# Retention score blocks: joint low/high query matmul and a two-engine evacuation of the scores

A Trainium2 kernel in raw Bass, reviewed for correctness before it was run.

## The reference

~~~python
import jax, jax.numpy as jnp
from jax import lax
import numpy as np
D_MODEL = 1024
BATCH = 1
SEQ = 512
DEPTH = 2
DEC_BATCH = 8
DEC_SEQ = 8
PAST_LEN = 4096
PAGE_SIZE = 128
N_META = 16
RET_HEADS = 4
RET_DK = 256
RET_DV = 512
RET_QK = RET_HEADS * RET_DK
RET_V = RET_HEADS * RET_DV
CHUNK = 128
ROPE_BASE = 10000.0
LRU_WIDTH = 1536
LRU_BLOCKS = 16
LRU_BLOCK = LRU_WIDTH // LRU_BLOCKS
CONV_W = 4
LRU_C = 8.0
EPS = 1e-6
SPLIT_IDX = (RET_QK,
             2 * RET_QK,
             2 * RET_QK + RET_V,
             2 * RET_QK + 2 * RET_V,
             2 * RET_QK + 2 * RET_V + LRU_WIDTH,
             2 * RET_QK + 2 * RET_V + 2 * LRU_WIDTH,
             2 * RET_QK + 2 * RET_V + 2 * LRU_WIDTH + D_MODEL)
IN_COLS = 2 * RET_QK + 2 * RET_V + 2 * LRU_WIDTH + 2 * D_MODEL
kernel_name = "hybrid_retention_rglru_meta_step"
def rmsnorm(x, g):
    xf = x.astype(jnp.float32)
    y = xf * lax.rsqrt(jnp.mean(xf * xf, axis=-1, keepdims=True) + EPS)
    return (y * g.astype(jnp.float32)).astype(x.dtype)
def rope(x, pos):
    half = x.shape[-1] // 2
    inv = ROPE_BASE ** (-jnp.arange(half, dtype=jnp.float32) / half)
    ang = pos.astype(jnp.float32)[:, None] * inv[None, :]
    cos = jnp.cos(ang)[None, :, None, :]
    sin = jnp.sin(ang)[None, :, None, :]
    xf = x.astype(jnp.float32)
    x1, x2 = xf[..., :half], xf[..., half:]
    return jnp.concatenate([x1 * cos - x2 * sin, x2 * cos + x1 * sin], axis=-1)
def retention_log_gamma():
    return jnp.log1p(-(2.0 ** (-5.0 - jnp.arange(RET_HEADS, dtype=jnp.float32))))
def retention_chunk(q, k, v, S, log_g):
    L = q.shape[1]
    idx = jnp.arange(L, dtype=jnp.float32)
    diff = idx[:, None] - idx[None, :]
    decay = jnp.where((diff >= 0)[None], jnp.exp(log_g[:, None, None] * jnp.maximum(diff, 0.0)[None]), 0.0)
    scores = jnp.einsum('blhd,bmhd->bhlm', q, k) * decay[None]
    inner = jnp.einsum('bhlm,bmhe->blhe', scores, v)
    cross_decay = jnp.exp(log_g[None, :] * (idx[:, None] + 1.0))
    cross = jnp.einsum('blhd,bhde->blhe', q, S) * cross_decay[None, :, :, None]
    state_decay = jnp.exp(log_g[None, :] * (L - 1.0 - idx)[:, None])
    S_new = jnp.exp(log_g * L)[None, :, None, None] * S + jnp.einsum(
        'blhd,blhe->bhde', k * state_decay[None, :, :, None], v)
    return inner + cross, S_new
def retention_prompt(q, k, v, log_g):
    B = q.shape[0]
    S0 = jnp.zeros((B, RET_HEADS, RET_DK, RET_DV), jnp.float32)
    o_meta, S = retention_chunk(q[:, :N_META], k[:, :N_META], v[:, :N_META], S0, log_g)
    def to_chunks(t):
        t = t[:, N_META:]
        n = t.shape[1] // CHUNK
        return t.reshape((B, n, CHUNK) + t.shape[2:]).swapaxes(0, 1)
    def body(S_c, qkv):
        qc, kc, vc = qkv
        o, S_n = retention_chunk(qc, kc, vc, S_c, log_g)
        return S_n, o
    S, o = lax.scan(body, S, (to_chunks(q), to_chunks(k), to_chunks(v)))
    o = o.swapaxes(0, 1).reshape(B, -1, RET_HEADS, RET_DV)
    return jnp.concatenate([o_meta, o], axis=1), S
def group_norm(o, g):
    mu = jnp.mean(o, axis=-1, keepdims=True)
    var = jnp.mean(jnp.square(o - mu), axis=-1, keepdims=True)
    y = (o - mu) * lax.rsqrt(var + EPS)
    B, L = o.shape[0], o.shape[1]
    return y.reshape(B, L, RET_V) * g.astype(jnp.float32)
def causal_conv(xb, buf, w, b):
    L = xb.shape[1]
    xp = jnp.concatenate([buf.astype(xb.dtype), xb], axis=1)
    y = b + sum(xp[:, j:j + L] * w[j] for j in range(CONV_W))
    return y, xp[:, -(CONV_W - 1):]
def rglru(xc, h0, w_r, b_r, w_i, b_i, lam):
    B, L, W = xc.shape
    xf = xc.astype(jnp.float32)
    xblk = xf.reshape(B, L, LRU_BLOCKS, LRU_BLOCK)
    r = jax.nn.sigmoid(jnp.einsum('blnc,ncd->blnd', xblk, w_r.astype(jnp.float32)).reshape(B, L, W) + b_r.astype(jnp.float32))
    i = jax.nn.sigmoid(jnp.einsum('blnc,ncd->blnd', xblk, w_i.astype(jnp.float32)).reshape(B, L, W) + b_i.astype(jnp.float32))
    log_a = -LRU_C * r * jax.nn.softplus(-lam.astype(jnp.float32))
    a = jnp.exp(log_a)
    bterm = jnp.sqrt(-jnp.expm1(2.0 * log_a)) * (i * xf)
    bterm = bterm.at[:, 0].add(a[:, 0] * h0.astype(jnp.float32))
    def comb(left, right):
        a1, b1 = left
        a2, b2 = right
        return a1 * a2, a2 * b1 + b2
    _, h = lax.associative_scan(comb, (a, bterm), axis=1)
    return h, h[:, -1]
def mixer_layer(x, pos, S0, conv_buf, h0, is_prompt, ln_g, w_in, cw, cb, w_r, b_r, w_i, b_i, lam, gn_g, w_a, w_b, w_o):
    B, L, _ = x.shape
    xn = rmsnorm(x, ln_g)
    proj = xn @ w_in
    q, k, v, z_a, x_b, z_b, g_a, g_b = jnp.split(proj, SPLIT_IDX, axis=-1)
    q = rope(q.reshape(B, L, RET_HEADS, RET_DK), pos)
    k = rope(k.reshape(B, L, RET_HEADS, RET_DK), pos) * (RET_DK ** -0.5)
    v = v.reshape(B, L, RET_HEADS, RET_DV).astype(jnp.float32)
    log_g = retention_log_gamma()
    if is_prompt:
        ret, S_new = retention_prompt(q, k, v, log_g)
    else:
        ret, S_new = retention_chunk(q, k, v, S0.astype(jnp.float32), log_g)
    o_a = group_norm(ret, gn_g).astype(x.dtype) * jax.nn.silu(z_a)
    xc, conv_new = causal_conv(x_b, conv_buf, cw, cb)
    h, h_last = rglru(xc, h0, w_r, b_r, w_i, b_i, lam)
    o_b = h.astype(x.dtype) * jax.nn.silu(z_b)
    merged = jax.nn.sigmoid(g_a) * (o_a @ w_a) + jax.nn.sigmoid(g_b) * (o_b @ w_b)
    return x + merged @ w_o, S_new, conv_new, h_last
def setup_inputs(seed: int = 0) -> dict:
    key = jax.random.key(seed)
    ks = jax.random.split(key, 24)
    f32 = jnp.float32
    a0 = jax.random.uniform(ks[12], (DEPTH, LRU_WIDTH), f32, 0.9, 0.999)
    return {
        "x_prompt": jax.random.normal(ks[0], (BATCH, SEQ, D_MODEL), f32),
        "x_sample": jax.random.normal(ks[1], (DEC_BATCH, DEC_SEQ, D_MODEL), f32),
        "state_ret": 0.3 * jax.random.normal(ks[2], (DEPTH, DEC_BATCH, RET_HEADS, RET_DK, RET_DV), f32),
        "state_conv": jax.random.normal(ks[3], (DEPTH, DEC_BATCH, CONV_W - 1, LRU_WIDTH), f32),
        "state_rglru": 0.5 * jax.random.normal(ks[4], (DEPTH, DEC_BATCH, LRU_WIDTH), f32),
        "meta_tokens": jax.random.normal(ks[5], (N_META, D_MODEL), f32),
        "ln_gain": 1.0 + 0.02 * jax.random.normal(ks[6], (DEPTH, D_MODEL), f32),
        "w_in": jax.random.normal(ks[7], (DEPTH, D_MODEL, IN_COLS), f32) * D_MODEL ** -0.5,
        "conv_w": jax.random.normal(ks[8], (DEPTH, CONV_W, LRU_WIDTH), f32) * CONV_W ** -0.5,
        "conv_b": 0.01 * jax.random.normal(ks[9], (DEPTH, LRU_WIDTH), f32),
        "w_r": jax.random.normal(ks[10], (DEPTH, LRU_BLOCKS, LRU_BLOCK, LRU_BLOCK), f32) * LRU_BLOCK ** -0.5,
        "b_r": 0.01 * jax.random.normal(ks[11], (DEPTH, LRU_WIDTH), f32),
        "w_i": jax.random.normal(ks[13], (DEPTH, LRU_BLOCKS, LRU_BLOCK, LRU_BLOCK), f32) * LRU_BLOCK ** -0.5,
        "b_i": 0.01 * jax.random.normal(ks[14], (DEPTH, LRU_WIDTH), f32),
        "lru_lambda": jnp.log(a0) - jnp.log1p(-a0),
        "gn_gain": 1.0 + 0.02 * jax.random.normal(ks[15], (DEPTH, RET_V), f32),
        "w_a": jax.random.normal(ks[16], (DEPTH, RET_V, D_MODEL), f32) * RET_V ** -0.5,
        "w_b": jax.random.normal(ks[17], (DEPTH, LRU_WIDTH, D_MODEL), f32) * LRU_WIDTH ** -0.5,
        "w_o": jax.random.normal(ks[18], (DEPTH, D_MODEL, D_MODEL), f32) * D_MODEL ** -0.5,
        "final_gain": 1.0 + 0.02 * jax.random.normal(ks[19], (D_MODEL,), f32),
    }
def reference(x_prompt, x_sample, state_ret, state_conv, state_rglru, meta_tokens, ln_gain, w_in, conv_w, conv_b,
              w_r, b_r, w_i, b_i, lru_lambda, gn_gain, w_a, w_b, w_o, final_gain):
    B = x_prompt.shape[0]
    meta = jnp.broadcast_to(meta_tokens.astype(x_prompt.dtype)[None], (B, N_META, D_MODEL))
    xp = jnp.concatenate([meta, x_prompt], axis=1)
    pos_p = jnp.arange(xp.shape[1], dtype=jnp.int32)
    xs = x_sample
    pos_s = PAST_LEN + jnp.arange(xs.shape[1], dtype=jnp.int32)
    ret_p, conv_p, h_p, ret_s, conv_s, h_s = [], [], [], [], [], []
    for l in range(DEPTH):
        params = (ln_gain[l], w_in[l], conv_w[l], conv_b[l], w_r[l], b_r[l], w_i[l], b_i[l], lru_lambda[l],
                  gn_gain[l], w_a[l], w_b[l], w_o[l])
        xp, S_pl, c_pl, h_pl = mixer_layer(
            xp, pos_p, None, jnp.zeros((B, CONV_W - 1, LRU_WIDTH), xp.dtype),
            jnp.zeros((B, LRU_WIDTH), jnp.float32), True, *params)
        xs, S_sl, c_sl, h_sl = mixer_layer(
            xs, pos_s, state_ret[l], state_conv[l], state_rglru[l], False, *params)
        ret_p.append(S_pl); conv_p.append(c_pl); h_p.append(h_pl)
        ret_s.append(S_sl); conv_s.append(c_sl); h_s.append(h_sl)
    y_prompt = rmsnorm(xp, final_gain)[:, N_META:]
    y_sample = rmsnorm(xs, final_gain)
    return (y_prompt, y_sample,
            jnp.stack(ret_p), jnp.stack(conv_p), jnp.stack(h_p),
            jnp.stack(ret_s), jnp.stack(conv_s), jnp.stack(h_s))
_drawn_inputs = setup_inputs
def setup_inputs(seed=0):
    import zlib
    import numpy as np
    out = dict(_drawn_inputs(seed))
    spreads = {}
    factors = {'b_r': 23.056, 'b_i': 8.0, 'gn_gain': 6.314, 'final_gain': 8.029}
    for name, (base, spread) in spreads.items():
        noise = np.random.default_rng([zlib.crc32(name.encode()), seed]).standard_normal(out[name].shape)
        drawn = base * np.exp(spread * noise) if base else spread * noise
        out[name] = __import__('jax').numpy.asarray(drawn.astype(out[name].dtype))
    for name, factor in factors.items():
        out[name] = (out[name] * factor).astype(out[name].dtype)
    return out
~~~

## The kernel before

This version passed the check below.

Parts that the change does not touch are left out, as marked.

~~~python
import concourse.bass as bass
from concourse import mybir
from contextlib import ExitStack
import numpy as np
D_MODEL, DEPTH, SEQ, N_META = 1024, 2, 512, 16
DEC_BATCH, DEC_SEQ, PAST_LEN = 8, 8, 4096
HEADS, DK, DV = 4, 256, 512
LRU, LRU_BLOCK, CONV_W, LRU_C = 1536, 96, 4, 8.0
EPS, ROPE_BASE = 1e-6, 10000.0
P = 128
TP = N_META + SEQ
TS = DEC_BATCH * DEC_SEQ
T = TP + TS
HALF = T // 2
HALVES = ((0, HALF), (HALF, T))
KT = D_MODEL // P
LT = LRU // P
GROUPS = 4
TB = 5
TAIL = T - 4 * P
TAILP = TP - 4 * P
BLK = [P, P, P, P, TAIL]
RING = 4
AHEAD = 3
S_RING = 4
PAIRS = ((0, 0), (0, 1), (1, 0), (1, 1), (1, 2), (2, 1), (2, 2))
GATE_ROWS = (((0, 0, 96),), ((0, 96, 128), (1, 0, 64)), ((1, 64, 128), (2, 0, 32)), ((2, 0, 128),))
GATE_RECTS = ((1, 0, 96, 128, 96, 128), (1, 2, 96, 128, 0, 64), (1, 1, 0, 64, 96, 128), (1, 3, 0, 64, 0, 64),
              (2, 3, 64, 128, 64, 128), (2, 5, 64, 128, 0, 32), (2, 4, 0, 32, 64, 128), (2, 6, 0, 32, 0, 32),
              (0, 0, 0, 128, 0, 128), (3, 6, 0, 128, 0, 128))
SCORE_JOBS = (((0, 0, 256, 0),), ((1, 0, P, 0), (2, 0, P, P)), ((3, 0, P, 0), (4, 0, TAIL, P)))
INNER = (((0, 0),), ((0, P), (1, 2 * P)), ((2, 3 * P),), ((3, 4 * P),))
STAGES = ((0, 1), (2,), (3,))
LATE = 2 * P
KEY_BLOCKS = ((0, 1), (2, 3), (4,))
STACK = 4
QUAD = 32
PAIRED = 2
GROWS = 4
GREW = 2 * PAIRED + 2 * STACK
ORDER = (0, 2, 5, 7, 1, 3, 4, 6)
RAW = 4
VALUE_ORDER = (4, 0, 1, 2, 3)
LOADS = ((0, 1), (1, 2), (2, 4), (4, 6), (6, 8))
WARM = 10
def cut(l):
    first = N_META if l == DEPTH - 1 else 0
    return ((first, (first + T) // 2), ((first + T) // 2, T))
def cut_of_norm(n):
# ... lines 50 to 54 left out
PARTS = len(pieces(0))
SC_TAIL = 5 * P
SC_W = SC_TAIL + P
ROWS = 32
XPAD = TP + 3 + DEC_BATCH * (DEC_SEQ + 3)
C_COS, C_SIN = 0, T
C_D4 = 2 * T
C_KD = C_D4 + HEADS * TAIL
C_GQ = C_KD + HEADS * TB
C_G8 = C_GQ + HEADS * DEC_SEQ
C_ID = C_G8 + HEADS
C_W = C_ID + P
L_LN, L_GN = 0, KT
L_CW = L_GN + HEADS * 4
L_CB = L_CW + LT * CONV_W
L_BR = L_CB + LT
L_BI = L_BR + LT
L_LAM = L_BI + LT
L_CST = L_LAM + LT
L_H0 = L_CST + LT * DEC_BATCH * 3
L_W = L_H0 + LT * DEC_BATCH
SEQS = 1 + DEC_BATCH
def constants():
# ... lines 78 to 81 left out
    pos = np.concatenate([np.arange(TP), np.tile(PAST_LEN + np.arange(DEC_SEQ), DEC_BATCH)]).astype(np.float32)
# ... lines 83 to 166 left out
UNITS = DEPTH * UNITS_LAYER
def trunk(nc, x_in, w_units, gate_w, packs, final_gain, consts, decay, state_ret,
          y_out, ret_p, ret_s, conv_out, h_out):
    f32, f32r = mybir.dt.float32, mybir.dt.float32r
    ALU, ACT = mybir.AluOpType, mybir.ActivationFunctionType
    MUL, ADD, SUB = ALU.mult, ALU.add, ALU.subtract
    ds = bass.ds
    ctx = ExitStack()
    with ctx:
        top = [nc.sbuf_base]
        def keep(name, shape, dt=f32):
            at = (top[0] + 31) // 32 * 32
            top[0] = at + int(np.prod(shape[1:])) * 4
            return nc.alloc_sbuf_tensor_at(name, shape, dt, offset=at)
        def alias(name, of_offset, shape, dt=f32):
            return nc.alloc_sbuf_tensor_at(name, shape, dt, offset=of_offset)
        xn_hi, xn_lo = keep("xn_hi", [P, KT, T], f32r), keep("xn_lo", [P, KT, T], f32r)
# ... lines 184 to 206 left out
                at = (at + 31) // 32 * 32
                out[name] = (at, nc.alloc_sbuf_tensor_at(name, shape, dt, offset=at))
                at += int(np.prod(shape[1:])) * 4
            assert at <= nc.sbuf_usable_end, (at, nc.sbuf_usable_end)
            return out
        R = place([("qk", [P, 4, T], f32), ("qk_hi", [P, 4, T], f32r), ("vo", [P, TB * 512], f32),
                   ("vtok_lo", [P, TB, DV], f32r), ("vtok_hi", [P, TB, DV], f32r),
                   ("ktok", [P, TB, DK], f32), ("ktok_hi", [P, TB, DK], f32r),
                   ("kst", [P, 2, DK], f32r), ("vst", [P, 2, DV], f32r), ("kst3", [P, DK], f32r),
                   ("sc", [P, SC_W], f32), ("sc_hi", [P, SC_W], f32r),
                   ("qt", [P, 2, TP - LATE], f32),
                   ("qt_hi", [P, 2, TP - LATE], f32r), ("stats", [P, TB, 6], f32), ("mv", [P, TB, 2], f32),
                   ("rstd_gn", [P, TB], f32),
                   ("zz", [P, 4, T], f32), ("qz", [P, 2, DEC_BATCH * QUAD], f32), ("S", [P, S_RING, 2, DV], f32)], region)
        qk, qk_hi, vo, vtok_lo, vtok_hi, ktok, ktok_hi, kst, vst, kst3, sc, sc_hi, zz, qz, S = (
            R[n][1] for n in ("qk", "qk_hi", "vo", "vtok_lo", "vtok_hi", "ktok", "ktok_hi", "kst", "vst", "kst3",
                              "sc", "sc_hi", "zz", "qz", "S"))
        qk_lo = alias("qk_lo", R["qk"][0], [P, 4, T], f32r)
        ktok_lo = alias("ktok_lo", R["ktok"][0], [P, TB, DK], f32r)
        sc_lo = alias("sc_lo", R["sc"][0], [P, SC_W], f32r)
        oa = alias("oa", R["qk"][0], [P, 4, T])
        oa_lo = alias("oa_lo", R["qk"][0], [P, 4, T], f32r)
        oa_hi = alias("oa_hi", R["qk_hi"][0], [P, 4, T], f32r)
        rot = alias("rot", R["zz"][0], [P, 2, T])
        so_far = []
        for stage, n in enumerate(("qk", "qk_hi")):
            so_far.append((alias(f"sofar_hi{stage}", R[n][0], [P, 2, DV], f32r),
                           alias(f"sofar_lo{stage}", R[n][0] + 2 * DV * 4, [P, 2, DV], f32r)))
        so_far.append(so_far[0])
        assert 4 * DV <= 4 * T
        Sp = alias("Sp", R["sc"][0], [P, 2, DV])
        assert 2 * DV <= 2 * SC_W
        qt, qt_hi = R["qt"][1], R["qt_hi"][1]
        qt_lo = alias("qt_lo", R["qt"][0], [P, 2, TP - LATE], f32r)
        stats, mv, rstd_gn = R["stats"][1], R["mv"][1], R["rstd_gn"][1]
        vst3 = alias("vst3", R["vo"][0] + 4 * DV * 4, [P, DV], f32r)
        o_tok = vo[:, :].rearrange("p (j e) -> p j e", j=TB)
# ... lines 244 to 276 left out
        x_scr = nc.dram_tensor("x_scr", [DEPTH - 1, P, KT * T], f32, kind="Internal").ap()
        k_scr = nc.dram_tensor("k_scr", [TAIL // 8, STACK, 8, DK], f32, kind="Internal").ap()
        v_scr = nc.dram_tensor("v_scr", [TAIL // 8, STACK, 8, DV], f32, kind="Internal").ap()
        pair = [ctx.enter_context(nc.psum_tensor(f"bank{i}", [P, 2 * 512], f32)) for i in range(RING // 2)]
        pair += [ctx.enter_context(nc.psum_tensor(n, [P, 2 * 512], f32)) for n in ("sums", "last")]
# ... lines 282 to 288 left out
        def sem(name):
            return ctx.enter_context(nc.semaphore(name))
# ... lines 291 to 293 left out
        bank_free = [sem(f"bank_free{i}") for i in range(RING)]
        const_in, trig_in, ones_ready, x_ready, x_stored, x_again = (sem(n) for n in (
            "const_in", "trig_in", "ones_ready", "x_ready", "x_stored", "x_again"))
        gain_in = sem("gain_in")
        xgh_ready, xg_ready = sem("xgh_ready"), sem("xg_ready")
        x_init = [sem(f"x_init{i}") for i in range(len(LOADS))]
        first_in, first_hi_ready, first_lo_ready, eps_ready = (sem(n) for n in (
            "first_in", "first_hi_ready", "first_lo_ready", "eps_ready"))
        sq_ready, sqs_ready, sum_ready, std_ready, xnf_ready, xnh_ready, xn_ready = (sem(n) for n in (
            "sq_ready", "sqs_ready", "sum_ready", "std_ready", "xnf_ready", "xnh_ready", "xn_ready"))
        lam_ready, lamexp_ready, par_ready = sem("lam_ready"), sem("lamexp_ready"), sem("par_ready")
        oapl_ready = sem("oapl_ready")
        qz_clear = sem("qz_clear")
        lp_in, dec_in, qk_ready = sem("lp_in"), sem("dec_in"), sem("qk_ready")
        qkh_ready, qkl_ready, kt_full, kt_free, kt_ready, kth_ready = (sem(n) for n in (
            "qkh_ready", "qkl_ready", "kt_full", "kt_free", "kt_ready", "kth_ready"))
        vth_ready, scm_ready, sch_ready, zero_ready, rest_ready, scr_in, st_in = (sem(n) for n in (
            "vth_ready", "scm_ready", "sch_ready", "zero_ready", "rest_ready", "scr_in", "st_in"))
        vscr_in = sem("vscr_in")
        v_tail_full, v_tail_ready = sem("v_tail_full"), sem("v_tail_ready")
        zt_ready, ktok_ready, vtok_ready, sc_ready = (sem(n) for n in (
            "zt_ready", "ktok_ready", "vtok_ready", "sc_ready"))
        oraw_ready, o_last_full, var_ready, rsd_ready, on_ready = (sem(n) for n in (
            "oraw_ready", "o_last_full", "var_ready", "rsd_ready", "on_ready"))
        s_in = [sem(f"s_in{i}") for i in range(S_RING)]
        s_out = [sem(f"s_out{i}") for i in range(S_RING)]
        s_upd, sp_ready, sp_out = sem("s_upd"), sem("sp_ready"), sem("sp_out")
        spx_hi, spx_lo, tail_full, state_full = sem("spx_hi"), sem("spx_lo"), sem("tail_full"), sem("state_full")
        grown_full, grown_free = sem("grown_full"), sem("grown_free")
        oa_ready, oah_ready, oal_ready, r_done, ret_stored = (sem(n) for n in (
            "oa_ready", "oah_ready", "oal_ready", "r_done", "ret_stored"))
        gwh_ready, gwl_ready, xch_ready, xcl_ready = (sem(n) for n in (
            "gwh_ready", "gwl_ready", "xch_ready", "xcl_ready"))
        gw_free, gw_in = sem("gw_free"), [sem("gw_in0"), sem("gw_in1")]
        xb_ready, xc_ready, zlt_ready, i_ready, at_ready, sqrt_ready, ob_ready = (sem(n) for n in (
            "xb_ready", "xc_ready", "zlt_ready", "i_ready", "at_ready", "sqrt_ready", "ob_ready"))
        gate_free, mix_in = sem("gate_free"), [sem("mix_in0"), sem("mix_in1")]
# ... lines 331 to 343 left out
        def psum_of(ph, name):
            return bank[PH[ph].index[name] % RING]
        def freed(ph, name):
            return bank_free[PH[ph].index[name] % RING]
        def wait_bank(eng, ph, l, it, name):
# ... lines 349 to 352 left out
        GROUP = [4] + [KT] * DEPTH
        NORM_AT = {1: (0, 1), 2: (2, 3), 3: (4, 5), 4: (6,), 5: (7,)}
# ... lines 355 to 383 left out
        def _(sp):
# ... lines 385 to 403 left out
            sp.wait_ge(zero_ready, 1)
            sp.dma_start(k_scr[:, 3], kst3[0:TAIL, :].bitcast(f32)).then_inc(scr_in, 16)
            for n in range(2):
                sp.dma_start(v_scr[:, 3, :, n * DK:n * DK + DK], kst3[0:TAIL, :].bitcast(f32)).then_inc(vscr_in, 16)
            def key_rows(hh):
                sp.wait_ge(ktok_ready, hh + 1)
                if hh:
                    sp.wait_ge(st_in, hh * 64)
                for n, src in enumerate((ktok_hi, ktok_lo, ktok_hi)):
                    sp.dma_start(k_scr[:, n], src[0:TAIL, 4, :].bitcast(f32)).then_inc(scr_in, 16)
            def key_stack(hh):
                if hh % HEADS == 0:
# ... lines 416 to 420 left out
            def value_rows(hh):
                sp.wait_ge(vth_ready, hh * TB + 1)
                for n in range(2):
                    sp.dma_start(v_scr[:, n], vtok_hi[0:TAIL, 4, :].bitcast(f32)).then_inc(vscr_in, 16)
                sp.wait_ge(v_tail_ready, hh + 1)
                sp.dma_start(v_scr[:, 2], vtok_lo[0:TAIL, 4, :].bitcast(f32)).then_inc(vscr_in, 16)
            def value_stack(hh):
                sp.wait_ge(vscr_in, 32 + hh * 48 + 48)
                sp.dma_start(vst[:, :, :].bitcast(f32), stacked(v_scr)).then_inc(st_in, 16)
                sp.dma_start(vst3[0:STACK * TAILP, :].bitcast(f32), v_scr[0:2].rearrange("s p r e -> (s p r) e"))\
# ... lines 431 to 460 left out
        def _(pool):
# ... lines 462 to 465 left out
            pool.dma_start(lp[:, KT:L_W], packs[0][:, KT:L_W]).then_inc(lp_in, 16)
            pool.dma_start(dec[:, :], decay[0]).then_inc(dec_in, 16)
            def power(tiles, rows, n):
                pool.wait_ge(var_ready, n)
                pool.tensor_tensor(rstd_gn[0:rows, tiles], mv[0:rows, tiles, 1], minus_half[0:rows, tiles],
                                   ALU.pow).then_inc(rsd_ready, 1)
            for l in range(0, DEPTH):
# ... lines 473 to 479 left out
                for h in range(0, HEADS):
# ... lines 481 to 515 left out
                    for k in range(3):
# ... lines 517 to 519 left out
                        pool.tensor_tensor(oa_lo[what], oa[what], oa_hi[what].bitcast(f32), SUB).then_inc(oapl_ready, 1)
                    pool.dma_start(dec[:, :], decay[ds(h + 1, 1)].rearrange("o p w -> (o p) w")).then_inc(dec_in, 16)
                    pool.wait_ge(sp_ready, hh + 1)
                    apart(pool)
# ... lines 524 to 534 left out
                def load_gates(g):
# ... lines 536 to 539 left out
                    for to, q, r0, r1, c0, c1 in GATE_RECTS:
                        pool.dma_start(dst[r0:r1, :, to, c0:c1], src[r0:r1, :, q, c0:c1]).then_inc(gw_in[g % 2], 16)
                def mix(g, to, tile, r0, r1, which):
                    left, right = (mix_hi, xc_hi) if which == 0 else (mix_lo, xc_lo)
                    pool.dma_start(left[r0:r1, to, :].bitcast(f32), right[r0:r1, tile, :].bitcast(f32))\
                        .then_inc(mix_in[to], 16)
                def mixes(g):
                    gg = l * GROUPS + g
# ... lines 548 to 584 left out
        def _(act):
            def root(n, which=(0, 1)):
                if 0 in which:
                    act.activation(tiny[:, 1, :], ones[:, 0:LT], ACT.Sqrt)
                for i in which:
                    a, b = cut_of_norm(n)[i]
                    act.wait_ge(sum_ready, 2 * n + i + 1)
                    act.activation(rstd[:, a:b], sums[i][:, 0:b - a], ACT.Sqrt, scale=1.0 / D_MODEL,
                                   bias=eps[:, 0:1]).then_inc(std_ready, 1)
            def square(n, k, of, cols=slice(0, T)):
                if k % GROUP[n]:
                    before = [j for j in range(k) if j % GROUP[n] and buffer(n, j) == buffer(n, k)]
# ... lines 597 to 632 left out
            for l in range(0, DEPTH):
# ... lines 634 to 638 left out
                for h in range(0, HEADS):
# ... lines 640 to 651 left out
                    for i in range(11):
                        if i == 4:
                            act.wait_ge(qk_ready, hh * 2 + 2)
                            act.activation(qk_hi[:, 2:4, :], qk[:, 2:4, :], ACT.Copy).then_inc(qkh_ready, 1)
                        if i >= 8:
                            tanh_z(i, (0,) if i == 10 else (0, 1))
                        if i == 7:
                            act.wait_ge(v_tail_full, hh + 1)
                            act.activation(vtok_hi[0:TAIL, 4, :], v_last[0:TAIL, :], ACT.Copy).then_inc(vth_ready, 1)
                        if i != 7:
                            split_hi(act, "R", l, h, i)
                        if h == 0:
                            for k in NORM_AT.get(i, ()):
                                norm_hi(k)
                        if i == 2:
                            act.wait_ge(qk_ready, hh * 2 + 1)
                            act.activation(qt_hi[:, :, :], qt[:, :, :], ACT.Copy)
                            act.activation(qk_hi[:, 0:2, :], qk[:, 0:2, :], ACT.Copy)
                            act.drain().then_inc(qkh_ready, 1)
                        if i == 5:
                            act.wait_ge(kt_ready, hh + 1)
                            act.activation(ktok_hi[:, 0:4, :], ktok[:, 0:4, :], ACT.Copy)
                            act.activation(ktok_hi[0:TAIL, 4, :], ktok[0:TAIL, 4, :], ACT.Copy)
                            act.drain().then_inc(kth_ready, 1)
                        if i == 7:
                            for j in VALUE_ORDER[1:]:
                                wait_job(act, "R", l, h, ("v", j))
                                act.activation(vtok_hi[:, j, :], v_bank(j)[:, :], ACT.Copy)\
                                   .then_inc(vth_ready, 1)
                            split_hi(act, "R", l, h, i)
                        if i == 9:
                            act.wait_ge(scm_ready, hh + 1)
                            act.activation(sc_hi[:, 0:SC_TAIL], sc[:, 0:SC_TAIL], ACT.Copy)
                            act.activation(sc_hi[0:TAIL, SC_TAIL:SC_W], sc[0:TAIL, SC_TAIL:SC_W], ACT.Copy)
                            act.drain().then_inc(sch_ready, 1)
                            high_state(0)
                    for j in range(4):
                        name = ("inner", j)
                        wait_job(act, "R", l, h, name)
                        act.activation(o_tok[:, j, :], psum_of("R", name)[:, :], ACT.Copy)\
                           .then_inc(freed("R", name), 1)
                        act.drain().then_inc(oraw_ready, 1)
                        if j == 1:
                            high_state(1)
                    high_state(2)
                    tanh_z(10, (1,))
                    act.wait_ge(tail_full, hh + 1)
                    for c in range(2):
                        act.activation(Sp[:, c, :], sums[c][:, :], ACT.Copy)
                    act.drain().then_inc(sp_ready, 1)
# ... lines 702 to 717 left out
                def xb(it, g, t):
# ... lines 719 to 725 left out
                    for n, (a, b) in enumerate(HALVES):
# ... lines 727 to 729 left out
                        if n == 0:
                            act.activation(xpad[:, t, 3:3 + HALF], ps[:, 0:HALF], ACT.Copy)\
                               .then_inc(freed("L", name), 1)
                        else:
                            act.activation(xpad[:, t, 3 + HALF:3 + TP], ps[:, 0:TP - HALF], ACT.Copy)
                            act.activation(xpad[:, t, TP + 3:].rearrange("p (b x) -> p b x", b=DEC_BATCH)[:, :, 3:],
                                           ps[:, TP - HALF:HALF].rearrange("p (b x) -> p b x", b=DEC_BATCH),
                                           ACT.Copy).then_inc(freed("L", name), 1)
                    act.drain().then_inc(xb_ready, 1)
                    new = conv_new[:, ds(it * 6 + (g * 3 + t), 1), :, :]
# ... lines 740 to 760 left out
                def gates(it, g, which):
                    for gate, (dst, bias) in enumerate(((rr, L_BR), (ii, L_BI))):
# ... lines 763 to 774 left out
                        if which == 3:
                            ins.then_inc(freed("L", (name[0], 0)), 1)
                            act.drain().then_inc(freed("L", name), 1)
                        else:
                            ins.then_inc(gate_free, 1)
                def tanh_g(ph, it, i):
                    for n, (a, b) in enumerate(cut(l)):
# ... lines 782 to 786 left out
                        act.activation(sg[:, ds(it * 4 + i, 1), a:b].rearrange("p o t -> p (o t)"),
                                       psum_of(ph, name)[:, 0:b - a], ACT.Tanh, scale=0.5)\
                           .then_inc(freed(ph, name), 1)
                        act.drain().then_inc(ga_ready if ph == "GA" else gb_ready, 1)
                xb(0, 0, 0)
# ... lines 792 to 885 left out
        def _(dve):
# ... lines 887 to 929 left out
            for l in range(0, DEPTH):
# ... lines 931 to 956 left out
                for h in range(0, HEADS):
                    hh = l * HEADS + h
                    def grow(c):
                        dve.wait_ge(grown_full, hh * GROWS + (c + 1))
                        for s in range(S_RING):
# ... lines 962 to 969 left out
                            else:
                                ins.then_inc(freed("R", ("grown", c, s - PAIRED)), 1)
                            if c == 1 and s % PAIRED:
                                dve.drain().then_inc(s_upd, 1)
                    def grow_four(c):
                        dve.wait_ge(grown_full, hh * GROWS + (PAIRED + c + 1))
                        for s in range(S_RING):
                            dve.wait_ge(s_in[s], (hh * (DEC_BATCH // S_RING) + 2) * 16)
                            dve.scalar_tensor_tensor(S[:, s, c, :], S[:, s, c, :], cst[:, ds(h + C_G8, 1)],
                                                     grown[s][:, :], MUL, ADD).then_inc(grown_free, 1)
                            if c == 1 and s % PAIRED:
                                dve.drain().then_inc(s_upd, 1)
                    def silu(i, which=(0, 1)):
                        for n in which:
# ... lines 984 to 987 left out
                            dve.scalar_tensor_tensor(zz[:, i - 8, a:b], zz[:, i - 8, a:b], 1.0,
                                                     psum_of("R", name)[:, 0:b - a], ADD, MUL)\
                               .then_inc(freed("R", name), 1)
                    def low_state(stage):
                        for c in range(2):
# ... lines 993 to 998 left out
                    for i in range(11):
                        turn = rot_k if h == 0 and i == 3 else rot
                        if i < 4:
                            at = i // 2 * 2
                            for n, (a, b) in enumerate(cut(l) if i < 2 else HALVES):
# ... lines 1004 to 1008 left out
                                if i % 2 == 0:
                                    dve.tensor_tensor(qk[:, at, a:b], ps, cos_now[:, a:b], MUL)
                                    dve.tensor_tensor(qk[:, at + 1, a:b], ps, sin_now[:, a:b], MUL)\
                                       .then_inc(freed("R", name), 1)
                                else:
                                    dve.tensor_tensor(turn[:, 0, a:b], ps, sin_now[:, a:b], MUL)
                                    dve.tensor_tensor(turn[:, 1, a:b], ps, cos_now[:, a:b], MUL)\
                                       .then_inc(freed("R", name), 1)
                            if h == 0 and i == 1:
                                norm(0)
# ... lines 1019 to 1066 left out
                        if i == 7:
                            dve.wait_ge(vth_ready, hh * TB + 1)
                            dve.tensor_tensor(vtok_lo[0:TAIL, 4, :], v_last[0:TAIL, :],
                                              vtok_hi[0:TAIL, 4, :].bitcast(f32), SUB).then_inc(v_tail_ready, 1)
                        if i not in (7, 9):
                            split_lo(dve, "R", l, h, i)
# ... lines 1073 to 1086 left out
                                              ktok_hi[0:TAIL, 4, :].bitcast(f32), SUB)
                            dve.drain().then_inc(ktok_ready, 1)
                        if i == 7:
                            for n, j in enumerate(VALUE_ORDER[1:]):
                                dve.wait_ge(vth_ready, hh * TB + (n + 2))
                                dve.tensor_tensor(vtok_lo[:, j, :], v_bank(j)[:, :], vtok_hi[:, j, :].bitcast(f32),
                                                  SUB).then_inc(freed("R", ("v", j)), 1)
                            dve.drain().then_inc(vtok_ready, 1)
                            split_lo(dve, "R", l, h, i)
                        if i == 9:
                            dve.memset(sc[:, SC_TAIL:SC_W], 0.0)
                            dve.drain()
                            name = ("score", 0)
                            wait_job(dve, "R", l, h, name)
                            dve.tensor_tensor(sc[:, 0:2 * P], psum_of("R", name)[:, 0:2 * P], dec[:, 0:2 * P], MUL)\
                               .then_inc(freed("R", name), 1)
                            name = ("score", 1)
                            wait_job(dve, "R", l, h, name)
                            dve.tensor_tensor(sc[:, 2 * P:4 * P].rearrange("p (j t) -> p j t", j=2),
                                              psum_of("R", name)[:, 0:2 * P].rearrange("p (j t) -> p j t", j=2),
                                              dec[:, 0:P].rearrange("p (o t) -> p o t", o=1).to_broadcast([P, 2, P]),
                                              MUL).then_inc(freed("R", name), 1)
                            name = ("score", 2)
                            wait_job(dve, "R", l, h, name)
                            dve.tensor_tensor(sc[:, 4 * P:5 * P], psum_of("R", name)[:, 0:P], dec[:, 0:P], MUL)
                            last, ps = sc[0:TAIL, SC_TAIL:SC_W], psum_of("R", name)[:, P:P + TAIL]
                            dve.tensor_tensor(last[:, 0:TAILP], ps[0:TAIL, 0:TAILP],
                                              cst[0:TAIL, ds(h * TAIL + C_D4, TAILP)], MUL)
                            dve.tensor_tensor(
                                last.rearrange("p (j r) -> p j r", j=4)[:, :, 16:32],
                                ps[0:TAIL, TAILP:TAIL].rearrange("p (j r) -> p j r", j=4),
                                cst[0:TAIL, ds(h * TAIL + (C_D4 + TAILP), TS)].rearrange("p (j r) -> p j r", j=4),
                                MUL).then_inc(freed("R", name), 1)
                            dve.drain().then_inc(scm_ready, 1)
                            dve.wait_ge(sch_ready, hh + 1)
                            dve.tensor_tensor(sc_lo[:, 0:SC_TAIL], sc[:, 0:SC_TAIL],
                                              sc_hi[:, 0:SC_TAIL].bitcast(f32), SUB)
                            dve.tensor_tensor(sc_lo[0:TAIL, SC_TAIL:SC_W], sc[0:TAIL, SC_TAIL:SC_W],
                                              sc_hi[0:TAIL, SC_TAIL:SC_W].bitcast(f32), SUB)
                            dve.drain().then_inc(sc_ready, 1)
                            low_state(0)
                            split_lo(dve, "R", l, h, i)
                    def variance(j, last):
                        rows = P
                        dve.wait_ge(oraw_ready, hh * TB + (j + 1))
# ... lines 1132 to 1142 left out
                    def low_oa(k):
                        what = (slice(None),) + pieces(l)[k]
                        dve.wait_ge(oah_ready, hh * PARTS + (k + 1))
                        dve.tensor_tensor(oa_lo[what], oa[what], oa_hi[what].bitcast(f32), SUB).then_inc(oal_ready, 1)
                    def gate(c, a, b, ps):
                        return dve.scalar_tensor_tensor(oa[:, c, a:b], ps, gn_half[:, ds(h * 4 + c, 1)], zz[:, c, a:b],
                                                        MUL, MUL)
# ... lines 1150 to 1159 left out
                    for c in range(3):
                        wait_job(dve, "R", l, h, ("oT", c))
                        gate(c, first, 4 * P, psum_of("R", ("oT", c))[:, first:]).then_inc(freed("R", ("oT", c)), 1)
                        dve.drain().then_inc(oa_ready, 1)
                        if c == 0:
# ... lines 1165 to 1173 left out
                    dve.drain()
                    gate(3, first, middle, ps[:, first:middle]).then_inc(freed("R", ("oT", 3)), 1)
                    dve.drain().then_inc(oa_ready, 1)
                    wait_job(dve, "R", l, h, ("oT", 4))
# ... lines 1178 to 1186 left out
                    dve.tensor_scalar(samples(oa[:, 3, TP:T]), transposed(3), gain, None, MUL)\
                       .then_inc(freed("R", ("oT", 4)), 1)
                    dve.drain().then_inc(oa_ready, 1)
                    low_oa(3)
# ... lines 1191 to 1199 left out
                    for two in range(KT // 2):
                        for n, (a, b) in enumerate(cut(l)):
                            for m in (2 * two, 2 * two + 1):
                                name = (("wa", m), n)
                                wait_job(dve, "R", l, h, name)
                                if h == 0:
                                    dve.tensor_copy(acc[:, m, a:b], psum_of("R", name)[:, 0:b - a])\
                                       .then_inc(freed("R", name), 1)
                                else:
                                    dve.tensor_tensor(acc[:, m, a:b], psum_of("R", name)[:, 0:b - a], acc[:, m, a:b],
                                                      ADD).then_inc(freed("R", name), 1)
                            if n == 0 and two % 2 == 0:
                                grow_four(two // 2)
# ... lines 1213 to 1243 left out
                def conv(it, g, t):
# ... lines 1245 to 1260 left out
                    dve.scalar_tensor_tensor(xc[:, t, TP:T].rearrange("p (b x) -> p b x", b=DEC_BATCH),
                                             xs[:, :, 3:11], w(3), cs[:, :, 0:8], MUL, ADD).then_inc(xc_ready, 1)
                def silu(it, g, t):
                    gg = l * GROUPS + it * 2 + g
                    for n, (a, b) in enumerate(cut(l)):
# ... lines 1266 to 1268 left out
                        dve.scalar_tensor_tensor(zl_of(g, t)[:, a:b], zl_of(g, t)[:, a:b], 1.0,
                                                 psum_of("L", name)[:, 0:b - a], ADD, MUL)\
                           .then_inc(freed("L", name), 1)
                def low_xc(gg, t):
                    dve.wait_ge(xch_ready, gg * 3 + (t + 1))
# ... lines 1274 to 1439 left out
        def _(pe):
            def three(ps, slot, at, x_hi, x_lo, first, last):
                cols = slice(at * P, at * P + P)
                pe.matmul(ps, w_hi[:, slot, cols], x_hi, start=first, stop=False)
# ... lines 1444 to 1448 left out
            def wait_unit(ph, l, it, i):
                p = PH[ph]
                pe.wait_ge(unit_lo, l * UNITS_LAYER + it * p.units + (p.unit0 + i + 1))
            def project(ph, l, it, tile, i, which=(0, 1), left=None):
                x_hi, x_lo = left or (xn_hi, xn_lo)
                every = ph == "R" and 2 <= tile[1] < 4 or ph == "L" and tile[2] < 3
                wait_unit(ph, l, it, i)
                for n in which:
# ... lines 1457 to 1462 left out
                    done(ph, name, ins)
            def project_first(ph, l, it, ready, first=0, left=None, sums_at=None, behind=3, parted=False):
                x_hi, x_lo = left or (xn_hi, xn_lo)
                columns = cut(l)
# ... lines 1467 to 1486 left out
            def square_sums(n, which=(0, 1)):
                parts = KT // GROUP[n]
                for i in which:
# ... lines 1490 to 1500 left out
                    ins.then_inc(sum_ready, 1)
            def three_of(ps, left_hi, left_lo, right_hi, right_lo, first, last):
                pe.matmul(ps, left_hi, right_hi, start=first, stop=False)
                pe.matmul(ps, left_lo, right_hi, start=False, stop=False)
# ... lines 1505 to 1508 left out
            for l in range(0, DEPTH):
                for h in range(0, HEADS):
# ... lines 1511 to 1521 left out
                    def grow(c):
                        pe.wait_ge(grown_free, hh * GREW + (c * PAIRED + 1))
                        for i in range(S_RING):
# ... lines 1525 to 1529 left out
                            elif i == PAIRED - 1:
                                ins.then_inc(grown_full, 1)
                    def growth(to, b, c):
                        rows = slice(b % 4 * ROWS, b % 4 * ROWS + 3 * DEC_SEQ)
                        return pe.matmul(to[:, :], kst[rows, b // 4, c * P:c * P + P], vst[rows, b // 4, :],
# ... lines 1535 to 1583 left out
                    keys(1)
                    values(1)
                    pe.wait_ge(kt_free, hh * 3 + 1)
                    keys(2)
                    values(2)
                    values(3)
                    project("R", l, h, ("proj", 8), 8)
                    cross(0)
                    pe.wait_ge(st_in, hh * 64 + 64)
                    pe.wait_ge(kt_free, hh * 3 + 3)
                    grow(0)
                    project("R", l, h, ("proj", 9), 9, (0,))
                    grow(1)
                    project("R", l, h, ("proj", 9), 9, (1,))
                    pe.wait_ge(qkl_ready, hh + 1)
                    for n, parts in enumerate(SCORE_JOBS):
                        name = ("score", n)
                        wait_bank(pe, "R", l, h, name)
                        for j, a, b, to in parts:
                            rows = BLK[j]
                            for c in range(2):
                                left, queries = slice(j * P, j * P + rows), slice(j * P + a, j * P + b)
                                ins = three_of(psum_of("R", name)[0:rows, to:to + b - a],
                                               qk_hi[:, 2 + c, left], qk_lo[:, 2 + c, left],
                                               qk_hi[:, c, queries], qk_lo[:, c, queries], c == 0, c == 1)
                        done("R", name, ins)
                    def prompt_state(stage):
                        for c in range(2):
                            cols = slice(c * P, c * P + P)
                            if stage:
                                pe.wait_ge(spx_lo, hh * 6 + (stage - 1) * 2 + c + 1)
                            for j in STAGES[stage]:
                                pe.matmul(sums[c][:, :], ktok_hi[:, j, cols], vtok_hi[:, j, :], start=j == 0, stop=False,
                                          skip_group_check=True)
                                pe.matmul(sums[c][:, :], ktok_lo[:, j, cols], vtok_hi[:, j, :], start=False, stop=False,
                                          skip_group_check=True)
                                ins = pe.matmul(sums[c][:, :], ktok_hi[:, j, cols], vtok_lo[:, j, :], start=False,
                                                stop=True, skip_group_check=True)
                            ins.then_inc(state_full, 1)
                    def inner(i):
                        name = ("inner", i)
                        wait_bank(pe, "R", l, h, name)
                        for n, (j, at) in enumerate(INNER[i]):
# ... lines 1627 to 1806 left out
def kernel(**inputs):
# ... lines 1808 to 1836 left out
    for name, v in ins.items():
        v = np.ascontiguousarray(v)
        arrays[f"in_{name}"] = v
        args.append(nc.dram_tensor(f"in_{name}", v.shape, mybir.dt.from_np(v.dtype), kind="ExternalInput").ap())
    for name, shape in outs.items():
        args.append(nc.dram_tensor(f"out_{name}", shape, mybir.dt.float32, kind="ExternalOutput").ap())
# ... lines 1843 to 1852 left out
~~~

## The change

For the square score blocks 1 to 3, the low and high halves of the queries become one 256-column moving operand under the stationary high keys, so each contraction half needs two matmuls instead of three. A view `qk_lohi` spanning the neighbouring `qk` and `qk_hi` buffers supplies that operand. PSUM then holds a low part and a high part side by side. The scalar engine copies the low part into `sc`, and the vector engine adds the high part and applies the decay.

~~~diff
--- before.py
+++ after.py
@@ -27,9 +27,9 @@
 GATE_ROWS = (((0, 0, 96),), ((0, 96, 128), (1, 0, 64)), ((1, 64, 128), (2, 0, 32)), ((2, 0, 128),))
 GATE_RECTS = ((1, 0, 96, 128, 96, 128), (1, 2, 96, 128, 0, 64), (1, 1, 0, 64, 96, 128), (1, 3, 0, 64, 0, 64),
               (2, 3, 64, 128, 64, 128), (2, 5, 64, 128, 0, 32), (2, 4, 0, 32, 64, 128), (2, 6, 0, 32, 0, 32),
               (0, 0, 0, 128, 0, 128), (3, 6, 0, 128, 0, 128))
-SCORE_JOBS = (((0, 0, 256, 0),), ((1, 0, P, 0), (2, 0, P, P)), ((3, 0, P, 0), (4, 0, TAIL, P)))
+SCORE_JOBS = (((0, 256, 0, False),), ((1, P, 0, True), (2, P, 2 * P, True)), ((3, P, 0, True), (4, TAIL, 2 * P, False)))
 INNER = (((0, 0),), ((0, P), (1, 2 * P)), ((2, 3 * P),), ((3, 4 * P),))
 STAGES = ((0, 1), (2,), (3,))
 LATE = 2 * P
 KEY_BLOCKS = ((0, 1), (2, 3), (4,))
@@ -221,8 +221,10 @@
         qk, qk_hi, vo, vtok_lo, vtok_hi, ktok, ktok_hi, kst, vst, kst3, sc, sc_hi, zz, qz, S = (
             R[n][1] for n in ("qk", "qk_hi", "vo", "vtok_lo", "vtok_hi", "ktok", "ktok_hi", "kst", "vst", "kst3",
                               "sc", "sc_hi", "zz", "qz", "S"))
         qk_lo = alias("qk_lo", R["qk"][0], [P, 4, T], f32r)
+        assert R["qk_hi"][0] == R["qk"][0] + 4 * T * 4
+        qk_lohi = alias("qk_lohi", R["qk"][0], [P, 2, 4, T], f32r)
         ktok_lo = alias("ktok_lo", R["ktok"][0], [P, TB, DK], f32r)
         sc_lo = alias("sc_lo", R["sc"][0], [P, SC_W], f32r)
         oa = alias("oa", R["qk"][0], [P, 4, T])
         oa_lo = alias("oa_lo", R["qk"][0], [P, 4, T], f32r)
@@ -308,9 +310,9 @@
         qkh_ready, qkl_ready, kt_full, kt_free, kt_ready, kth_ready = (sem(n) for n in (
             "qkh_ready", "qkl_ready", "kt_full", "kt_free", "kt_ready", "kth_ready"))
         vth_ready, scm_ready, sch_ready, zero_ready, rest_ready, scr_in, st_in = (sem(n) for n in (
             "vth_ready", "scm_ready", "sch_ready", "zero_ready", "rest_ready", "scr_in", "st_in"))
-        vscr_in = sem("vscr_in")
+        vscr_in, scl_ready = sem("vscr_in"), sem("scl_ready")
         v_tail_full, v_tail_ready = sem("v_tail_full"), sem("v_tail_ready")
         zt_ready, ktok_ready, vtok_ready, sc_ready = (sem(n) for n in (
             "zt_ready", "ktok_ready", "vtok_ready", "sc_ready"))
         oraw_ready, o_last_full, var_ready, rsd_ready, on_ready = (sem(n) for n in (
@@ -679,8 +681,15 @@
                                 act.activation(vtok_hi[:, j, :], v_bank(j)[:, :], ACT.Copy)\
                                    .then_inc(vth_ready, 1)
                             split_hi(act, "R", l, h, i)
                         if i == 9:
+                            for n, two in ((1, 2), (2, 1)):
+                                name = ("score", n)
+                                wait_job(act, "R", l, h, name)
+                                act.activation(sc[:, 2 * n * P:(2 * n + two) * P].rearrange("p (j t) -> p j t", j=two),
+                                               psum_of("R", name)[:, 0:2 * two * P]
+                                               .rearrange("p (j s t) -> p j s t", j=two, s=2)[:, :, 0, :], ACT.Copy)\
+                                   .then_inc(scl_ready, 1)
                             act.wait_ge(scm_ready, hh + 1)
                             act.activation(sc_hi[:, 0:SC_TAIL], sc[:, 0:SC_TAIL], ACT.Copy)
                             act.activation(sc_hi[0:TAIL, SC_TAIL:SC_W], sc[0:TAIL, SC_TAIL:SC_W], ACT.Copy)
                             act.drain().then_inc(sch_ready, 1)
@@ -1101,16 +1110,22 @@
                             dve.tensor_tensor(sc[:, 0:2 * P], psum_of("R", name)[:, 0:2 * P], dec[:, 0:2 * P], MUL)\
                                .then_inc(freed("R", name), 1)
                             name = ("score", 1)
                             wait_job(dve, "R", l, h, name)
-                            dve.tensor_tensor(sc[:, 2 * P:4 * P].rearrange("p (j t) -> p j t", j=2),
-                                              psum_of("R", name)[:, 0:2 * P].rearrange("p (j t) -> p j t", j=2),
-                                              dec[:, 0:P].rearrange("p (o t) -> p o t", o=1).to_broadcast([P, 2, P]),
-                                              MUL).then_inc(freed("R", name), 1)
+                            two = sc[:, 2 * P:4 * P].rearrange("p (j t) -> p j t", j=2)
+                            dve.wait_ge(scl_ready, hh * 2 + 1)
+                            dve.tensor_tensor(two, psum_of("R", name).rearrange("p (j s t) -> p j s t", j=2, s=2)[:, :, 1, :],
+                                              two, ADD).then_inc(freed("R", name), 1)
+                            dve.drain()
+                            dve.tensor_tensor(two, two, dec[:, 0:P].rearrange("p (o t) -> p o t", o=1)
+                                              .to_broadcast([P, 2, P]), MUL)
                             name = ("score", 2)
                             wait_job(dve, "R", l, h, name)
-                            dve.tensor_tensor(sc[:, 4 * P:5 * P], psum_of("R", name)[:, 0:P], dec[:, 0:P], MUL)
-                            last, ps = sc[0:TAIL, SC_TAIL:SC_W], psum_of("R", name)[:, P:P + TAIL]
+                            dve.wait_ge(scl_ready, hh * 2 + 2)
+                            dve.tensor_tensor(sc[:, 4 * P:5 * P], psum_of("R", name)[:, P:2 * P], sc[:, 4 * P:5 * P], ADD)
+                            dve.drain()
+                            dve.tensor_tensor(sc[:, 4 * P:5 * P], sc[:, 4 * P:5 * P], dec[:, 0:P], MUL)
+                            last, ps = sc[0:TAIL, SC_TAIL:SC_W], psum_of("R", name)[:, 2 * P:2 * P + TAIL]
                             dve.tensor_tensor(last[:, 0:TAILP], ps[0:TAIL, 0:TAILP],
                                               cst[0:TAIL, ds(h * TAIL + C_D4, TAILP)], MUL)
                             dve.tensor_tensor(
                                 last.rearrange("p (j r) -> p j r", j=4)[:, :, 16:32],
@@ -1598,15 +1613,22 @@
                     pe.wait_ge(qkl_ready, hh + 1)
                     for n, parts in enumerate(SCORE_JOBS):
                         name = ("score", n)
                         wait_bank(pe, "R", l, h, name)
-                        for j, a, b, to in parts:
+                        for j, wide, to, both in parts:
                             rows = BLK[j]
                             for c in range(2):
-                                left, queries = slice(j * P, j * P + rows), slice(j * P + a, j * P + b)
-                                ins = three_of(psum_of("R", name)[0:rows, to:to + b - a],
-                                               qk_hi[:, 2 + c, left], qk_lo[:, 2 + c, left],
-                                               qk_hi[:, c, queries], qk_lo[:, c, queries], c == 0, c == 1)
+                                left, queries = slice(j * P, j * P + rows), slice(j * P, j * P + wide)
+                                if both:
+                                    ps = psum_of("R", name)[:, to:to + 2 * wide]
+                                    pe.matmul(ps.rearrange("p (s t) -> p s t", s=2), qk_hi[:, 2 + c, left],
+                                              qk_lohi[:, :, c, queries], start=c == 0, stop=False)
+                                    ins = pe.matmul(ps[:, wide:2 * wide], qk_lo[:, 2 + c, left], qk_hi[:, c, queries],
+                                                    start=False, stop=c == 1)
+                                else:
+                                    ins = three_of(psum_of("R", name)[0:rows, to:to + wide],
+                                                   qk_hi[:, 2 + c, left], qk_lo[:, 2 + c, left],
+                                                   qk_hi[:, c, queries], qk_lo[:, c, queries], c == 0, c == 1)
                         done("R", name, ins)
                     def prompt_state(stage):
                         for c in range(2):
                             cols = slice(c * P, c * P + P)
~~~

## The check

The check is the build for the chip, then a run in the instruction-level simulator with its race detector on. The run must end, and the outputs must be finite and agree with the reference within bounds. The ways it can end:

A. it passes
B. a data race: two accesses to the same memory (SBUF, PSUM or DRAM) that nothing orders, a PSUM bank conflict among them
C. a semaphore race: a wait that different increments can meet, or an increment or clear that is not ordered with a wait and can change what the wait sees
D. deadlock or hang: instructions wait on each other for ever, whether the build finds the cycle, the simulator stops, or the run times out
E. NaN or inf turns up in an output or on the way
F. wrong values: finite, but they differ from the reference by more than the check allows
G. a read of memory that was never written or still holds another tile's data, or an access out of bounds
H. the build refuses the kernel: no space, an operand or instruction that the hardware rules do not allow, or a check of the builder such as low-precision accumulation
I. the chip stops the program with an error

## The review, before the run

**Layout of the view.** T = 528 + 64 = 592, so `qk` takes 4·592·4 = 9472 bytes, which is 296·32. `place` rounds to 32, so `qk_hi` follows directly and the new assert holds. `qk_lohi[:, :, c, queries]` reads low then high of query half c, two runs of 128. The data is ordered as before by `pe.wait_ge(qkl_ready, hh + 1)`. The region is reused (`so_far`, `oa`) only after the score jobs are done.

**PSUM columns.** Score 1 uses 0:256 and 256:512, exactly one bank. Score 2 uses 0:256 and 256:336 (TAIL = 80). The readers agree: `[:, :, 0, :]` is the low part, `[:, :, 1, :]` and `P:2 * P` are the high part, and the tail starts at `2 * P`.

**Accumulation.** At c = 0 the 256-wide matmul starts the group. The `qk_lo` matmul then adds onto the high half, whose bits are already set. At c = 1 both accumulate. The next block's start clears bits, not data, and the previous block is complete by then. The sum is k_hi·q_lo + (k_hi·q_hi + k_lo·q_hi), the same three products.

**Group bookkeeping.** The closing `stop=c == 1` is on a matmul that writes only `ps[:, wide:2 * wide]`; no matmul that writes the low columns carries a stop. The Trainium skill's page "PSUM — Partial Sum Buffer" says last_mm has no observable effect on hardware, so values are safe. There does exist a group check, since `prompt_state` passes `skip_group_check=True` and these matmuls do not. A check per bank is satisfied; a check per element would object to the scalar engine's read or to the next start.

**Semaphores.** `scl_ready` gets two increments per head. DVE waits for `hh * 2 + 1` and `hh * 2 + 2`, which match. ACT is the only incrementer and works in order. `freed("R", name)` still gets one increment per job, from DVE, after it has waited for ACT's read. PE therefore cannot overwrite a bank that ACT is reading.

**Bank conflicts.** ACT finishes with a score bank before DVE touches it. While ACT reads score 2, DVE may read score 0 or 1; these are consecutive ring entries in different banks.

**Deadlock.** ACT now waits for PE's score jobs, and DVE waits for ACT. PE's score jobs need only `qkl_ready` and banks freed by earlier DVE work. ACT's work before this point (`tanh_z(9)`, `split_hi`) already had to finish before `sch_ready`, on which DVE waited before. No cycle appears.

**Same-engine hazards.** On DVE a `drain()` stands between each ADD into `sc` and the MUL reading it. `dve.drain().then_inc(scm_ready, 1)` covers the last MULs. ACT's `sc_hi` copy waits for `scm_ready`. Each `tensor_tensor` has at most one PSUM input.

**Reuse of `sc`.** ACT now writes `sc[:, 2P:5P]` earlier than it used to touch this region, after only `wait_job`. `Sp` aliases `sc`, and its store from the previous head reads those bytes. The wait on that store is in lines not shown; it is not next to the DVE memset. If DVE makes it before its last frees for `grow(1)`, the chain DVE → `wait_bank` → PE → `wait_job` orders ACT too. A wait placed later than that would not be carried to ACT by this chain. Last head's PE reads of `sc_lo` are ordered, since ACT waited for `tail_full`.

**Shapes.** Output and moving operand are both [128, 2, 128]. With `two=1` the rearranges give [P, 1, 128] on both sides. `psum_of(...)` is rearranged without slicing, which an access pattern allows.

The least trusted places are the low half that is never stopped, under the group check, and ACT's early write into `sc` against the `Sp` store. Neither shows a definite fault: the first is harmless to the values, and the second is probably covered by the bank chain.

A 66%, B 11%, C 1%, D 3%, E 1%, F 3%, G 5%, H 9%, I 1%

Forecast: A

## The result

The version read memory that it had not written, or went out of bounds.

~~~text
RuntimeError: Attempt to read data for sbuf tensor qk_lohi_90 (id: 47) accessed memory that's potentially conflicting with
  - qk_hi_70 (line 208, 
~~~

## The repair

A later version passed the same check. Against the failing version:

~~~diff
--- before.py
+++ after.py
@@ -212,24 +212,24 @@
         R = place([("qk", [P, 4, T], f32), ("qk_hi", [P, 4, T], f32r), ("vo", [P, TB * 512], f32),
                    ("vtok_lo", [P, TB, DV], f32r), ("vtok_hi", [P, TB, DV], f32r),
                    ("ktok", [P, TB, DK], f32), ("ktok_hi", [P, TB, DK], f32r),
                    ("kst", [P, 2, DK], f32r), ("vst", [P, 2, DV], f32r), ("kst3", [P, DK], f32r),
                    ("sc", [P, SC_W], f32), ("sc_hi", [P, SC_W], f32r),
                    ("qt", [P, 2, TP - LATE], f32),
                    ("qt_hi", [P, 2, TP - LATE], f32r), ("stats", [P, TB, 6], f32), ("mv", [P, TB, 2], f32),
                    ("rstd_gn", [P, TB], f32),
                    ("zz", [P, 4, T], f32), ("qz", [P, 2, DEC_BATCH * QUAD], f32), ("S", [P, S_RING, 2, DV], f32)], region)
-        qk, qk_hi, vo, vtok_lo, vtok_hi, ktok, ktok_hi, kst, vst, kst3, sc, sc_hi, zz, qz, S = (
-            R[n][1] for n in ("qk", "qk_hi", "vo", "vtok_lo", "vtok_hi", "ktok", "ktok_hi", "kst", "vst", "kst3",
+        qk, vo, vtok_lo, vtok_hi, ktok, ktok_hi, kst, vst, kst3, sc, sc_hi, zz, qz, S = (
+            R[n][1] for n in ("qk", "vo", "vtok_lo", "vtok_hi", "ktok", "ktok_hi", "kst", "vst", "kst3",
                               "sc", "sc_hi", "zz", "qz", "S"))
-        qk_lo = alias("qk_lo", R["qk"][0], [P, 4, T], f32r)
         assert R["qk_hi"][0] == R["qk"][0] + 4 * T * 4
         qk_lohi = alias("qk_lohi", R["qk"][0], [P, 2, 4, T], f32r)
+        qk_lo, qk_hi = qk_lohi[:, 0, :, :], qk_lohi[:, 1, :, :]
         ktok_lo = alias("ktok_lo", R["ktok"][0], [P, TB, DK], f32r)
         sc_lo = alias("sc_lo", R["sc"][0], [P, SC_W], f32r)
         oa = alias("oa", R["qk"][0], [P, 4, T])
         oa_lo = alias("oa_lo", R["qk"][0], [P, 4, T], f32r)
         oa_hi = alias("oa_hi", R["qk_hi"][0], [P, 4, T], f32r)
         rot = alias("rot", R["zz"][0], [P, 2, T])
         so_far = []
         for stage, n in enumerate(("qk", "qk_hi")):
             so_far.append((alias(f"sofar_hi{stage}", R[n][0], [P, 2, DV], f32r),
~~~

## Why

**The fault.** The change adds one more named tensor over bytes that already have several names: `qk_lohi = alias("qk_lohi", R["qk"][0], [P, 2, 4, T], f32r)`. This tensor covers the buffer `qk` and its neighbour `qk_hi`.

The new name is only read. Its one use in the change is the moving operand `qk_lohi[:, :, c, queries]`. No line that the change leaves alone can write through a name that did not exist before.

The high halves are written as `qk_hi`, for example by `act.activation(qk_hi[:, 0:2, :], qk[:, 0:2, :], ACT.Copy)`. That `qk_hi` is a separate tensor, allocated in `place`. The line number in the message fits: counting on from the gap that ends at 206, line 208 is `out[name] = (at, nc.alloc_sbuf_tensor_at(name, shape, dt, offset=at))`. The low halves went by `qk_lo`, another alias, whose writing lines are left out.

**Order of events.** In each head, PE waits at `pe.wait_ge(qkl_ready, hh + 1)`. Score job 0 has `both` false and reads `qk_hi` and `qk_lo` under the names they were written with. Job 1 starts with part `(1, P, 0, True)`, and its first matmul at `c` = 0 is the first read through `qk_lohi` in program order.

The simulator keeps account of which tensor owns each byte. The bytes at `R["qk_hi"][0]` still belong to `qk_hi`, so it refuses the read: "accessed memory that's potentially conflicting with" `qk_hi_70`. The new assert proves that the addresses adjoin. It has no bearing on who owns the bytes.

The many older aliases did not trip this check. Where both sides are printed, the bytes are written again through the alias's name before they are read through it. `sc_lo` is an example: DVE writes it over `sc` before it signals `sc_ready`.

**The repair.** The line that removes the fault is `qk_lo, qk_hi = qk_lohi[:, 0, :, :], qk_lohi[:, 1, :, :]`. Both names are now slices of one tensor. Every write of a high or low half is a write to `qk_lohi`, and the joint read meets bytes that its own tensor owns.

Deleting `qk_lo = alias(...)` and dropping `qk_hi` from the unpacked tuple are tidying, since the later assignment would rebind both names anyway (not run). The entry `("qk_hi", [P, 4, T], f32r)` stays in `place` to reserve the bytes, and the assert still ties its offset to the view.

The repair moves no address and changes no instruction or semaphore. It corrects what the simulator is told about ownership, and no wrong data lay underneath. The repaired version passes with the same joint matmuls, `scl_ready` and two-engine evacuation, so those parts were sound under this check.

**Not settled.** The message is cut off within its first entry. Whether it also listed `qk_lo` is not shown, though by the same rule those bytes conflict too. The printed part also does not name the refused instruction; job 1's first matmul follows from the code.

## On a chip

The objection on record is the checker's. The Trainium skill's page "SBUF — State Buffer" says that an operand is a start address with step and count pairs, so the chip sees no tensor names. By the code the pattern addresses the right bytes after the wait on `qkl_ready`, and the repaired version passes in the simulator with the same addresses; neither version is shown on a chip.

## The review in hindsight

The review forecast A with 66% and gave G 5%. The step that went wrong is "Layout of the view": "`qk_lohi[:, :, c, queries]` reads low then high of query half c, two runs of 128. The data is ordered as before by `pe.wait_ge(qkl_ready, hh + 1)`." The address arithmetic and the ordering are right. What went unchecked is under which tensor the bytes had been written, and so who owned them when the matmul read them.

The printed text was enough. The diff introduces `qk_lohi`, reads it once and writes it nowhere, while ACT writes `qk_hi[:, 2:4, :]` and `qk_hi[:, 0:2, :]` into a tensor that `place` allocates separately. A tensor that is newly allocated in a change and only read there has no writer under its own name.

Both "least trusted places" were elsewhere. The unstopped low half and ACT's early write into `sc` are unchanged in the repaired version, which passed.

## What to carry to other kernels

When a change adds an alias over existing buffers, list the writes that go through that tensor or a slice of it. If there are none, a simulator that tracks which tensor owns each byte will refuse a read like this matmul operand's, even where address, layout and ordering are all correct. To read two neighbouring buffers as one operand, allocate one tensor over both and make the old names slices of it. An assert that two offsets adjoin proves the layout only.
